# A change to a kernel

A Trainium2 kernel in raw Bass. Each change is traced through the code before it is run; then its result is given, and at the end why.

## The inputs

From the reference program:

~~~python
D_MODEL = 1024
BATCH = 1
SEQ = 256
DEPTH = 2
PLE_DIM = 256
FOX_HEADS = 8
FOX_HEAD_DIM = 64
FOX_WIDTH = FOX_HEADS * FOX_HEAD_DIM
Q_BLOCK = 128
POOL_WINDOWS = (2, 4, 8, 16)
POOL_GROUPS = 4
POOL_GROUP_DIM = 128
POOL_WIDTH = POOL_GROUPS * POOL_GROUP_DIM
GDN_HEADS = 4
GDN_HEAD_DIM = 128
GDN_WIDTH = GDN_HEADS * GDN_HEAD_DIM
GDN_CONV = 4
GDN_CHUNK = 64
N_BRANCHES = 3
IN_SPLITS = (3 * FOX_WIDTH, FOX_HEADS, POOL_WIDTH, 3 * GDN_WIDTH, GDN_HEADS, GDN_HEADS, GDN_WIDTH, N_BRANCHES * D_MODEL)
IN_WIDTH = sum(IN_SPLITS)
PEER_HEADS = 8
PEER_KEYS = 128
PEER_N_EXPERTS = PEER_KEYS * PEER_KEYS
PEER_QUERY_DIM = 256
PEER_HALF = PEER_QUERY_DIM // 2
PEER_TOPK = 16
PEER_TOKEN_BLOCK = 128
DEEPNORM_ALPHA = (2 * DEPTH) ** 0.25
DEEPNORM_BETA = (8 * DEPTH) ** -0.25
LN_EPS = 1e-5
RMS_EPS = 1e-6
L2_EPS = 1e-6
kernel_name = "hybrid_fox_pool_gdn_peer_deepnorm"
_drawn_inputs = setup_inputs
def setup_inputs(seed: int = 0) -> dict:
    key = jax.random.key(seed)
    ks = jax.random.split(key, 26)
    f32 = jnp.float32
    nrm = lambda k, shape, s: jax.random.normal(k, shape, f32) * s
    dt = jnp.exp(jax.random.uniform(ks[9], (DEPTH, GDN_HEADS), f32, math.log(1e-3), math.log(1e-1)))
    return {
        "x": nrm(ks[0], (BATCH, SEQ, D_MODEL), 1.0),
        "p": nrm(ks[1], (DEPTH, BATCH, SEQ, PLE_DIM), 1.0),
        "w_in": nrm(ks[2], (DEPTH, D_MODEL, IN_WIDTH), D_MODEL ** -0.5),
        "fox_fb": 3.0 + nrm(ks[3], (DEPTH, FOX_HEADS), 0.5),
        "pool_w": nrm(ks[4], (DEPTH, POOL_GROUPS, POOL_GROUP_DIM, POOL_GROUP_DIM), POOL_GROUP_DIM ** -0.5),
        "pool_scale": 1.0 + nrm(ks[5], (DEPTH, POOL_WIDTH), 0.1),
        "gdn_conv": nrm(ks[6], (DEPTH, GDN_CONV, 1, 3 * GDN_WIDTH), GDN_CONV ** -0.5),
        "gdn_a_log": jnp.log(jax.random.uniform(ks[7], (DEPTH, GDN_HEADS), f32, 1.0, 16.0)),
        "gdn_dt_bias": dt + jnp.log(-jnp.expm1(-dt)),
        "gdn_norm": 1.0 + nrm(ks[8], (DEPTH, GDN_HEAD_DIM), 0.05),
        "w_branch": nrm(ks[10], (DEPTH, N_BRANCHES, FOX_WIDTH, D_MODEL), FOX_WIDTH ** -0.5),
        "w_out": nrm(ks[11], (DEPTH, D_MODEL, D_MODEL), D_MODEL ** -0.5 * DEEPNORM_BETA),
        "ln1_g": 1.0 + nrm(ks[12], (DEPTH, D_MODEL), 0.05),
        "ln1_b": nrm(ks[13], (DEPTH, D_MODEL), 0.02),
        "peer_wq": nrm(ks[14], (DEPTH, D_MODEL, PEER_HEADS * PEER_QUERY_DIM), D_MODEL ** -0.5),
        "peer_k1": nrm(ks[15], (DEPTH, PEER_HEADS, PEER_KEYS, PEER_HALF), PEER_HALF ** -0.5),
        "peer_k2": nrm(ks[16], (DEPTH, PEER_HEADS, PEER_KEYS, PEER_HALF), PEER_HALF ** -0.5),
        "peer_u": nrm(ks[17], (DEPTH, PEER_N_EXPERTS, D_MODEL), D_MODEL ** -0.5),
        "peer_v": nrm(ks[18], (DEPTH, PEER_N_EXPERTS, D_MODEL), DEEPNORM_BETA),
        "ple_gate": nrm(ks[19], (DEPTH, D_MODEL, D_MODEL), D_MODEL ** -0.5),
        "ple_proj": nrm(ks[20], (DEPTH, PLE_DIM, D_MODEL), PLE_DIM ** -0.5 * DEEPNORM_BETA),
        "ln2_g": 1.0 + nrm(ks[21], (DEPTH, D_MODEL), 0.05),
        "ln2_b": nrm(ks[22], (DEPTH, D_MODEL), 0.02),
    }
def setup_inputs(seed=0):
    import zlib
    import numpy as np
    out = dict(_drawn_inputs(seed))
    spreads = {}
    factors = {}
    for name, (base, spread) in spreads.items():
        noise = np.random.default_rng([zlib.crc32(name.encode()), seed]).standard_normal(out[name].shape)
        drawn = base * np.exp(spread * noise) if base else spread * noise
        out[name] = __import__('jax').numpy.asarray(drawn.astype(out[name].dtype))
    for name, factor in factors.items():
        out[name] = (out[name] * factor).astype(out[name].dtype)
    return out
~~~

## The kernel

This version passes the check below. Parts that the changes do not touch are left out, as marked.

~~~python
from contextlib import ExitStack
import numpy as np
import concourse.bass as bass
from concourse import mybir
F32 = mybir.dt.float32
U32 = mybir.dt.uint32
ALU = mybir.AluOpType
ACT = mybir.ActivationFunctionType
AX_X = mybir.AxisListType.X
P = 128
D = 1024
KT = D // P
T = 256
NB = T // P
DEPTH = 2
PLE = 256
FH, FD = 8, 64
GH, GD = 4, 128
CHUNK = 64
WINDOWS = (2, 4, 8, 16)
CONV = 4
BW = 512
EH, KEYS, TOPK = 8, 128, 16
NE = KEYS * KEYS
ALPHA = (2 * DEPTH) ** 0.25
LN_EPS, RMS_EPS, L2_EPS = 1e-5, 1e-6, 1e-6
MASKED = -1e30
LEVELS = 6
CAND_RUNS = ((0, 1, 16), (1, 1, 8), (2, 1, 5), (3, 1, 4), (4, 1, 3), (5, 3, 2), (8, 8, 1))
NCAND = sum(n * w for _, n, w in CAND_RUNS)
U_POOL, U_GDN, U_Z, U_FQ, U_FK, U_FV, U_GATE, U_BR, U_OUT, U_WQ, U_KEYS, U_PLEG = 0, 1, 4, 5, 6, 7, 8, 14, 17, 19, 23, 24
UNITS = 26
UCOLS = 4096
WSLOTS = 3
C_ID, C_TRI, C_ONES, C_BTRI, C_AFTER, C_ZERO, C_CMASK, C_DMASK = (i * P for i in range(8))
C_LEV = 8 * P
C_BAND = C_LEV + LEVELS * P
C_IOTA = C_BAND + 3 * 4 * P
C_SIGN = C_IOTA + 64
NCONST = C_SIGN + 16
Q_CONV, Q_PSC, Q_NORM = 0, 48, 52
Q_BIAS, Q_ALOG = 56, 72
Q_WS = 80
Q_PW = Q_WS + KT * 16
Q_PT = Q_PW + 512
NPARAM = Q_PT + 2 * T
RING = 8
RANKS = EH * TOPK
def steps():
    s = [("hT", b, q) for b in range(2) for q in range(2)]
    s += [("small", 0), ("small", 1), ("pool", 0), ("pool", 1), ("softplus",)]
    s += [("gdn", 0, 0), ("gdn", 0, 1), ("cum", 0), ("cum", 1)]
    s += [("gdn", 1, 0), ("gdn", 1, 1), ("gbc", 0), ("gbc", 1)]
    s += [("gdn", 2, 0), ("gdn", 2, 1), ("pooled", 0), ("pooled", 1), ("z", 0), ("z", 1)]
    s += [("poolmix", 0), ("poolmix", 1)]
    s += [("tr", 0, 0), ("tr", 1, 0), ("tr", 2, 0), ("fq", 0), ("fq", 1)]
    s += [("t4", k, 0) for k in range(4)]
    s += [("tr", 0, 1), ("tr", 1, 1), ("tr", 2, 1), ("fk", 0), ("fk", 1)]
    s += [("t4", k, 1) for k in range(4)]
    s += [("lt", 0), ("at", 0), ("lt", 1), ("at", 1), ("fv", 0), ("fv", 1), ("t0", 0), ("t0", 1)]
    fox = []
    for b in range(2):
        for hp in range(4):
            fox.append(("fs", b, hp))
            if hp:
                fox += [("pt", b, hp - 1), ("fo", b, hp - 1)]
        fox += [("pt", b, 3), ("fo", b, 3), ("foT", b)]
    gates = [("gate", n, c, b) for n in range(3) for c in range(2) for b in range(2)]
    chain = []
    for lev in range(1, LEVELS):
        chain.append([("y", b, lev) for b in range(2)])
        chain.append([(k, b, lev) for b in range(2) for k in (("ty", "uy") if lev < LEVELS - 1 else ("uy",))])
    chain.append([("wT", 0), ("wT", 1)])
    for b in range(2):
        for c in range(2):
            chain.append([("vn", b, c)])
            chain.append([("o", b, c)] + ([("dS", b, c)] if (b, c) != (1, 1) else []))
        chain.append([("onorm", b)])
    fill = [fox[i:i + 3] for i in range(0, len(fox), 3)] + [[g] for g in gates]
    tail = [("oT", 0), ("oT", 1)]
    for i in range(max(len(chain), len(fill))):
        s += chain[i] if i < len(chain) else []
        s += fill[i] if i < len(fill) else []
    s += tail
    s += [("br", n, c, b) for n in range(3) for c in range(2) for b in range(2)]
    s += [("mT", b, q) for b in range(2) for q in range(2)]
    s += [("out", c, b) for c in range(2) for b in range(2)]
    s += [("ln1", 0), ("h1T", 0, 0), ("h1T", 0, 1), ("ln1", 1), ("h1T", 1, 0), ("h1T", 1, 1)]
    s += [("wq", u, p) for u in range(4) for p in range(2)]
    s += [("sc", 0, g) for g in range(4)] + [("sc", 1, g) for g in range(4)]
    s += [("topk", 0)]
    for c in range(2):
        s += [("pg", c, 0), ("pg", c, 1), ("pp", c, 0), ("pp", c, 1)]
    s += [("experts", 0), ("ln2", 0), ("topk", 1), ("experts", 1), ("ln2", 1)]
    return s
NO_BANK = {"softplus", "onorm", "ln1", "ln2", "topk", "experts"}
STEPS = steps()
FILLS = [s for s in STEPS if s[0] not in NO_BANK]
NBANK = 6
def build(nc, x, weights, params, lnrows, consts, experts, out):
    with ExitStack() as ctx:
        def sb(name, cols, dt=F32):
            return ctx.enter_context(nc.sbuf_tensor(name, [P, cols], dt))
        def sem(name):
            return ctx.enter_context(nc.semaphore(name))
        cst = sb("cst", NCONST)
# ... lines 107 to 109 left out
        hT = sb("hT", KT * T).rearrange("p (k t) -> p k t", k=KT)
        wring = sb("wring", WSLOTS * UCOLS).rearrange("p (s n) -> p s n", s=WSLOTS)
        arena = sb("arena", 28196)
        def at(off, n):
            return arena[:, off:off + n]
# ... lines 115 to 136 left out
        DT = at(25636, 1024).rearrange("p (b n) -> p b n", b=2)
# ... lines 138 to 144 left out
        scs = at(16384, 4096).rearrange("p (b l n) -> p b l n", b=2, l=16)
        base = at(20480, 2048).rearrange("p (b d) -> p b d", b=2)
        tv = at(22528, 256).rearrange("p (l k) -> p l k", l=16)
        tif = at(22784, 256).rearrange("p (l k) -> p l k", l=16)
        cand = at(23040, 400).rearrange("p (h c) -> p h c", h=8)
        candi = at(23440, 400).rearrange("p (h c) -> p h c", h=8)
        top = at(23840, 128).rearrange("p (h k) -> p h k", h=8)
        posf = at(23968, 128).rearrange("p (h k) -> p h k", h=8)
        eq = at(24096, 1600).rearrange("p (h k c) -> p h k c", h=2, k=16)
        idxf = at(25696, 128).rearrange("p (h k) -> p h k", h=8)
        texp = at(25824, 128).rearrange("p (h k) -> p h k", h=8)
        diag = at(25952, 512).rearrange("p (i n) -> p i n", i=4)
        tiu = sb("tiu", 256, U32)[:, :].rearrange("p (l k) -> p l k", l=16)
        posu = sb("posu", 128, U32)[:, :].rearrange("p (h k) -> p h k", h=8)
        idxu = sb("idxu", NB * RANKS, U32)
        stage = sb("stage", 16, U32)
        wts = sb("wts", NB * RANKS)
        wst, dots, gel = sb("wst", 16), sb("dots", 16), sb("gel", 16)
        tsum, trec = sb("tsum", 8), sb("trec", 8)
# ... lines 164 to 176 left out
        psum = ctx.enter_context(nc.psum_tensor("psum", [P, NBANK, 512], F32))
        acc = ctx.enter_context(nc.psum_tensor("acc", [P, D], F32))
# ... lines 179 to 183 left out
        after = cst[:, C_AFTER:C_AFTER + P]
# ... lines 185 to 187 left out
        def lev(i):
            return cst[:, C_LEV + i * P:C_LEV + (i + 1) * P]
        def band(kind, g):
            return cst[:, C_BAND + (4 * kind + g) * P:][:, 0:P]
        def heads(ap, n=GH):
            return ap.rearrange("p (h d) -> p h d", h=n)
        def over(ap, n):
            return ap.unsqueeze(2).broadcast_to([ap.shape[0], ap.shape[1], n])
        def each(ap, n):
            return ap.unsqueeze(1).broadcast_to([ap.shape[0], n, ap.shape[1]])
        consts_in, x_in, out_sent = sem("consts_in"), sem("x_in"), sem("out_sent")
        params_in, ln_in = sem("params_in"), sem("ln_in")
        unit_in = [sem(f"unit_in{i}") for i in range(WSLOTS)]
        unit_used = [sem(f"unit_used{i}") for i in range(WSLOTS)]
        bank_filled = [sem(f"bank_filled{i}") for i in range(NBANK)]
        bank_drained = [sem(f"bank_drained{i}") for i in range(NBANK)]
        dve_step, act_step, pe_step = sem("dve_step"), sem("act_step"), sem("pe_step")
# ... lines 205 to 212 left out
        top_ready, texp_ready, idx_ready = (sem(n) for n in ("top_ready", "texp_ready", "idx_ready"))
        slot_in = [sem(f"slot_in{i}") for i in range(RING)]
        idx_staged, wts_staged = sem("idx_staged"), sem("wts_staged")
        dot_ready, gelu_ready, diag_ready, row_used = (sem(n) for n in ("dot_ready", "gelu_ready", "diag_ready", "row_used"))
        acc_filled, acc_drained, base_ready = sem("acc_filled"), sem("acc_drained"), sem("base_ready")
        def place(L, step):
            n = L * len(FILLS) + FILLS.index(step)
            return n % NBANK, n // NBANK
        def bank(L, step):
            return psum[:, place(L, step)[0], :]
        def filled(L, step):
            b, use = place(L, step)
            return bank_filled[b], use + 1
        def drained(L, step):
            b, use = place(L, step)
            return bank_drained[b], use + 1
        def wt(L, u):
            return wring[:, (L * UNITS + u) % WSLOTS, :]
        block = ctx.enter_context(nc.Block())
        @block.sync
        def _(sp):
            sp.dma_start(cst[:, :], consts[:, :]).then_inc(consts_in, 16)
            for b in range(NB):
                sp.dma_start(h[:, b, :], x[b * P:(b + 1) * P, :]).then_inc(x_in, 16)
            full, rest = divmod(DEPTH * UNITS, WSLOTS)
            for s in range(WSLOTS):
                sp.dma_start(wring[:, s, :], weights[s]).then_inc(unit_in[s], 16)
            with sp.Fori(1, full) as r:
                for s in range(WSLOTS):
                    sp.wait_ge(unit_used[s], r)
                    sp.nop(nofuse=True)
                    sp.dma_start(wring[:, s, :], weights[bass.ds(r * WSLOTS + s, 1)].rearrange("a p n -> p (a n)")).then_inc(unit_in[s], 16)
            for s in range(rest):
                sp.wait_ge(unit_used[s], full)
                sp.dma_start(wring[:, s, :], weights[full * WSLOTS + s]).then_inc(unit_in[s], 16)
            for b in range(NB):
                sp.wait_ge(h2_ready, (DEPTH - 1) * NB + b + 1)
                sp.dma_start(out[b * P:(b + 1) * P, :], h[:, b, :]).then_inc(out_sent, 16)
            sp.wait_ge(out_sent, 16 * NB)
        @block.gpsimd
        def _(pool):
            pool.dma_start(par[:, :], params[0]).then_inc(params_in, 16)
            pool.dma_start(lnr[:, :], lnrows[0, 0]).then_inc(ln_in, 16)
            pool.sem_inc(row_used, RING)
            pool.wait_ge(consts_in, 16)
            for L in range(DEPTH):
                for step in STEPS:
                    kind = step[0]
                    if kind == "y" and step[2] < LEVELS - 1:
                        _, b, l = step
                        pool.wait_ge(*filled(L, step))
                        nc.gpsimd.tensor_tensor(heads(Xm[:, b, :]), heads(lt[:, b, :]), each(lev(l + 1), GH), ALU.mult).then_inc(x_ready, 1)
                    if kind == "topk" and step[1] == 0:
                        pool.wait_ge(h1_ready, NB * (L + 1))
                        pool.dma_start(lnr[:, :], lnrows[L, 1]).then_inc(ln_in, 16)
                    if kind == "experts":
                        b = step[1]
                        n0 = (L * NB + b) * RANKS
                        pool.wait_ge(idx_ready, L * NB + b + 1)
                        pool.wait_ge(*filled(L, ("sc", 1, 3)))
                        with pool.Fori(0, EH) as r:
                            for i in range(TOPK):
                                pool.wait_ge(row_used, r * TOPK + (n0 + i + 1))
                                pool.nop(nofuse=True)
                                if i % RING == 0:
                                    nc.gpsimd.tensor_copy(stage[:, i:i + RING], idxu[:, bass.ds(r * TOPK + (b * RANKS + i), RING)]).then_inc(idx_staged, 1)
                                    pool.wait_ge(idx_staged, r * 2 + ((L * NB + b) * 2 * EH + i // RING + 1))
                                    pool.nop(nofuse=True)
                                nc.gpsimd.indirect_dma_start(
                                    slots[:, i % RING, :], None, experts[:, :],
                                    bass.IndirectOffsetOnAxis(stage[:, i:i + 1], 0)).then_inc(slot_in[i % RING], 16)
                        if b == 0 and L + 1 < DEPTH:
                            pool.wait_ge(*filled(L, ("pp", 1, 1)))
                            pool.dma_start(par[:, :], params[L + 1]).then_inc(params_in, 16)
                    if kind == "ln2" and step[1] == 1 and L + 1 < DEPTH:
                        pool.wait_ge(h2_ready, NB * (L + 1))
                        pool.dma_start(lnr[:, :], lnrows[L + 1, 0]).then_inc(ln_in, 16)
        @block.tensor
        def _(pe):
# ... lines 292 to 294 left out
            def unit(L, u):
                n = L * UNITS + u
                pe.wait_ge(unit_in[n % WSLOTS], 16 * (n // WSLOTS + 1))
                return wt(L, u)
            def token_major(ps, w, src, b, kt, c0, width, step):
                for k in range(kt):
                    last = mm(ps[:, 0:width], src[:, k, b * P:(b + 1) * P], w[:, k * step + c0:k * step + c0 + width], start=k == 0, stop=k == kt - 1)
                return last
            def feature_major(ps, w, p):
                for i in range(2):
                    for k in range(KT):
                        last = mm(ps[:, i * T:(i + 1) * T], w[:, k * 512 + (2 * p + i) * P:][:, 0:P], hT[:, k, :], start=k == 0, stop=k == KT - 1)
                return last
            for L in range(DEPTH):
                for step in FILLS + [("experts", 0), ("experts", 1)]:
# ... lines 310 to 538 left out
                    elif kind == "pg":
                        _, c, b = step
                        last = token_major(ps, unit(L, U_PLEG + c), hT, b, KT, 0, 512, 512)
                        frees = U_PLEG + c if b else None
                    elif kind == "pp":
                        _, c, b = step
                        pT = par[:, Q_PT:Q_PT + 2 * T].rearrange("p (k t) -> p k t", k=2)
                        last = token_major(ps, wt(L, U_KEYS)[:, 2048:4096], pT, b, 2, c * 512, 512, D)
                        frees = U_KEYS if (b and c) else None
# ... lines 548 to 552 left out
        def _(act):
            AC = nc.scalar.activation
            links = [0]
            def link(ins):
                links[0] += 1
                ins.then_inc(act_step, 1)
                act.wait_ge(act_step, links[0])
            def inv_sqrt(dst, src, tmp, ready):
                link(AC(tmp, src, ACT.Ln))
                AC(dst, tmp, ACT.Exp, scale=-0.5).then_inc(ready, 1)
            act.wait_ge(consts_in, 16)
            for L in range(DEPTH):
                for step in STEPS:
# ... lines 566 to 584 left out
                    if kind == "topk":
                        act.wait_ge(top_ready, L * NB + step[1] + 1)
                        AC(texp, texp, ACT.Exp).then_inc(texp_ready, 1)
                        continue
                    if kind == "experts":
                        n0 = (L * NB + step[1]) * RANKS
                        with act.Fori(0, EH) as r:
# ... lines 592 to 595 left out
                        continue
# ... lines 597 to 699 left out
        def _(dve):
            TT, TS, STT, CP = nc.vector.tensor_tensor, nc.vector.tensor_scalar, nc.vector.scalar_tensor_tensor, nc.vector.tensor_copy
            links = [0]
            def link(ins):
                links[0] += 1
                ins.then_inc(dve_step, 1)
                dve.wait_ge(dve_step, links[0])
            def layer_norm(r, b, n):
                nc.vector.bn_stats(bst[:, 0:6], r[:, 0:512])
                link(nc.vector.bn_stats(bst[:, 6:12], r[:, 512:1024]))
                link(nc.vector.bn_aggr(mv[:, :], bst[:, :]))
                TS(mv[:, 1:2], mv[:, 1:2], LN_EPS, None, ALU.add).then_inc(var_ready, 1)
                dve.wait_ge(rstd_ready, n)
                link(TS(r, r, mv[:, 0:1], rstd[:, 0:1], ALU.subtract, ALU.mult))
                link(TT(r, r, lnr[:, 0:D], ALU.mult))
                return TT(h[:, b, :], r, lnr[:, D:2 * D], ALU.add)
            dve.sem_inc(diag_ready, 1)
            dve.wait_ge(consts_in, 16)
            for L in range(DEPTH):
                for step in STEPS:
# ... lines 720 to 770 left out
                    if kind == "topk":
                        b = step[1]
                        dve.wait_ge(*drained(L, ("sc", b, 3)))
                        for li in range(16):
                            last = nc.vector.max(tv[:, li, 0:8], scs[:, b, li, :])
                        link(last)
                        for li in range(16):
                            last = nc.vector.max_index(tiu[:, li, 0:8], tv[:, li, 0:8], scs[:, b, li, :])
                        link(last)
                        for li in range(16):
                            last = nc.vector.match_replace(scs[:, b, li, :], tv[:, li, 0:8], scs[:, b, li, :], -3e38)
                        link(last)
                        for li in range(16):
                            last = nc.vector.max(tv[:, li, 8:16], scs[:, b, li, :])
                        link(last)
                        for li in range(16):
                            last = nc.vector.max_index(tiu[:, li, 8:16], tv[:, li, 8:16], scs[:, b, li, :])
                        link(last)
                        link(CP(tif, tiu))
                        v2 = tv.rearrange("p (h s) k -> p h s k", s=2)
                        i2 = tif.rearrange("p (h s) k -> p h s k", s=2)
                        link(TS(i2[:, :, 0, :], i2[:, :, 0, :], float(KEYS), None, ALU.mult))
                        col = 0
                        for a, n, w in CAND_RUNS:
                            for dst, src in ((cand, v2), (candi, i2)):
                                if n == 1:
                                    o_ = dst[:, :, col:col + w]
                                    i0 = src[:, :, 0, a:a + 1].broadcast_to([P, 8, w])
                                    i1 = src[:, :, 1, 0:w]
                                else:
                                    o_ = dst[:, :, col:col + n * w].rearrange("p h (n w) -> p h n w", n=n)
                                    i0 = src[:, :, 0, a:a + n].unsqueeze(3).broadcast_to([P, 8, n, w])
                                    i1 = src[:, :, 1, 0:w].unsqueeze(2).broadcast_to([P, 8, n, w])
                                last = TT(o_, i0, i1, ALU.add)
                            col += n * w
                        link(last)
                        for hd in range(EH):
                            last = nc.vector.max(top[:, hd, 0:8], cand[:, hd, :])
                        link(last)
                        for hd in range(EH):
                            last = nc.vector.max_index(posu[:, hd, 0:8], top[:, hd, 0:8], cand[:, hd, :])
                        link(last)
                        for hd in range(EH):
                            last = nc.vector.match_replace(cand[:, hd, :], top[:, hd, 0:8], cand[:, hd, :], -3e38)
                        link(last)
                        for hd in range(EH):
                            last = nc.vector.max(top[:, hd, 8:16], cand[:, hd, :])
                        link(last)
                        for hd in range(EH):
                            last = nc.vector.max_index(posu[:, hd, 8:16], top[:, hd, 8:16], cand[:, hd, :])
                        link(last)
                        TT(texp, top, over(top[:, :, 0], TOPK), ALU.subtract).then_inc(top_ready, 1)
                        link(CP(posf, posu))
                        for h2 in range(0, EH, 2):
                            places = cst[:, C_IOTA:C_IOTA + NCAND].unsqueeze(1).unsqueeze(1).broadcast_to([P, 2, 16, NCAND])
                            link(TT(eq, places, posf[:, h2:h2 + 2, :].unsqueeze(3).broadcast_to([P, 2, 16, NCAND]), ALU.is_equal))
                            link(TT(eq, eq, candi[:, h2:h2 + 2, :].unsqueeze(2).broadcast_to([P, 2, 16, NCAND]), ALU.mult))
                            link(nc.vector.tensor_reduce(idxf[:, h2:h2 + 2, :], eq, AX_X, ALU.add))
                        link(TS(idxu[:, b * RANKS:(b + 1) * RANKS].rearrange("p (h k) -> p h k", h=8), idxf, float(L * NE), None, ALU.add))
                        dve.wait_ge(texp_ready, L * NB + b + 1)
                        link(nc.vector.tensor_reduce(tsum[:, :], texp, AX_X, ALU.add))
                        link(nc.vector.reciprocal(trec[:, :], tsum[:, :]))
                        TT(wts[:, b * RANKS:(b + 1) * RANKS].rearrange("p (h k) -> p h k", h=8), texp, over(trec[:, :], TOPK), ALU.mult).then_inc(idx_ready, 1)
                        continue
                    if kind == "experts":
                        b = step[1]
                        n0 = (L * NB + b) * RANKS
                        r0 = (L * NB + b) * EH
                        dve.wait_ge(idx_ready, L * NB + b + 1)
                        with dve.Fori(0, EH) as r:
                            dve.wait_ge(diag_ready, r * TOPK + (n0 + 1))
                            dve.nop(nofuse=True)
                            CP(wst[:, :], wts[:, bass.ds(r * TOPK + b * RANKS, TOPK)]).then_inc(wts_staged, 1)
                            for i in range(TOPK + 2):
                                if i < TOPK:
                                    s = i % RING
                                    dve.wait_ge(slot_in[s], r * 32 + (n0 // RING + i // RING + 1) * 16)
                                    dve.nop(nofuse=True)
                                    nc.vector.tensor_tensor_reduce(slots[:, s, 0:D], slots[:, s, 0:D], h[:, b, :], 1.0, 0.0, ALU.mult, ALU.add, dots[:, i:i + 1]).then_inc(dot_ready, 1)
                                if i >= 2:
                                    j = i - 2
                                    if j == 0:
                                        dve.wait_ge(wts_staged, r + (r0 + 1))
                                    dve.wait_ge(gelu_ready, r * TOPK + (n0 + j + 1))
                                    dve.wait_ge(row_used, r * TOPK + (n0 + j + RING - 3))
                                    dve.nop(nofuse=True)
                                    TS(diag[:, j % 4, :], ident, gel[:, j:j + 1], wst[:, j:j + 1], ALU.mult, ALU.mult).then_inc(diag_ready, 1)
                        continue
                    if kind in NO_BANK:
# ... lines 860 to 1019 left out
        for kind, (rb, tb) in enumerate(((0, 0), (0, 1), (1, 1))):
# ... lines 1021 to 1027 left out
def k_tiles(w):
    k, n = w.shape
    return w.reshape(k // P, P, n).transpose(1, 0, 2).reshape(P, -1)
def kernel(x, p, w_in, fox_fb, pool_w, pool_scale, gdn_conv, gdn_a_log, gdn_dt_bias, gdn_norm, w_branch, w_out,
# ... lines 1032 to 1035 left out
        ln1_g, ln1_b, peer_wq, peer_k1, peer_k2, peer_u, peer_v, ple_gate, ple_proj, ln2_g, ln2_b = (
            np.asarray(a) for a in (x, p, w_in, fox_fb, pool_w, pool_scale, gdn_conv, gdn_a_log, gdn_dt_bias, gdn_norm,
                                    w_branch, w_out, ln1_g, ln1_b, peer_wq, peer_k1, peer_k2, peer_u, peer_v, ple_gate,
                                    ple_proj, ln2_g, ln2_b))
# ... lines 1040 to 1047 left out
    units = np.empty((DEPTH * UNITS, P, UCOLS), np.float32)
    params = np.zeros((DEPTH, P, NPARAM), np.float32)
    lnrows = np.empty((DEPTH, 2, P, 2 * D), np.float32)
    for L in range(DEPTH):
        u = units[L * UNITS:(L + 1) * UNITS]
# ... lines 1053 to 1056 left out
        for c in range(2):
            u[U_OUT + c] = k_tiles(w_out[L][:, c * BW:(c + 1) * BW])
            u[U_PLEG + c] = k_tiles(ple_gate[L][:, c * BW:(c + 1) * BW])
        for c in range(4):
            u[U_WQ + c] = k_tiles(peer_wq[L][:, c * BW:(c + 1) * BW])
        keys = np.stack([peer_k1[L], peer_k2[L]], 1)
        u[U_KEYS][:, 0:2048] = keys.transpose(3, 0, 1, 2).reshape(P, -1)
        u[U_KEYS][:, 2048:4096] = k_tiles(ple_proj[L])
# ... lines 1065 to 1077 left out
    experts = np.concatenate([peer_u.reshape(DEPTH * NE, D), peer_v.reshape(DEPTH * NE, D)], 1)
# ... lines 1079 to 1081 left out
    args = [nc.dram_tensor(n + "_dram", a.shape, F32, kind="ExternalInput").ap() for n, a in arrays.items()]
    out = nc.dram_tensor("out_dram", (T, D), F32, kind="ExternalOutput").ap()
# ... lines 1084 to 1087 left out
~~~

## The check

Each version is built for the chip and then run in the instruction-level simulator with its race detector on. The run must end, and the outputs must be finite and agree with the reference within bounds. A version can fail by a data race, a semaphore race, a deadlock, NaN or inf, wrong values, a read of memory that it has not written, or a refusal by the build. The simulator fills memory that was never written with NaN and refuses most reads of bytes that still belong to an earlier tile.

## Change 1, to the kernel above

~~~diff
--- before.py
+++ after.py
@@ -28,8 +28,12 @@
 LEVELS = 6
 CAND_RUNS = ((0, 1, 16), (1, 1, 8), (2, 1, 5), (3, 1, 4), (4, 1, 3), (5, 3, 2), (8, 8, 1))
 NCAND = sum(n * w for _, n, w in CAND_RUNS)
-U_POOL, U_GDN, U_Z, U_FQ, U_FK, U_FV, U_GATE, U_BR, U_OUT, U_WQ, U_KEYS, U_PLEG = 0, 1, 4, 5, 6, 7, 8, 14, 17, 19, 23, 24
-UNITS = 26
+U_POOL, U_GDN, U_Z, U_FQ, U_FK, U_FV, U_GATE, U_BR, U_OUT = 0, 1, 4, 5, 6, 7, 8, 14, 17
+U_PLE, U_WQ, U_KEYS, U_PLE1 = 19, 22, 26, 27
+UNITS = 29
+KINDS = 26
+M_PLE, M_WQ = 19, 22
+UNIT_KIND = [*range(26), M_PLE + 2, M_PLE, M_PLE + 1]
 UCOLS = 4096
 WSLOTS = 3
 C_ID, C_TRI, C_ONES, C_BTRI, C_AFTER, C_ZERO, C_CMASK, C_DMASK = (i * P for i in range(8))
@@ -46,6 +50,7 @@
 NPARAM = Q_PT + 2 * T
 RING = 8
 RANKS = EH * TOPK
+SELECT_LINKS = 20
 def steps():
     s = [("hT", b, q) for b in range(2) for q in range(2)]
     s += [("small", 0), ("small", 1), ("pool", 0), ("pool", 1), ("softplus",)]
@@ -84,16 +89,15 @@
     s += tail
     s += [("br", n, c, b) for n in range(3) for c in range(2) for b in range(2)]
     s += [("mT", b, q) for b in range(2) for q in range(2)]
-    s += [("out", c, b) for c in range(2) for b in range(2)]
-    s += [("ln1", 0), ("h1T", 0, 0), ("h1T", 0, 1), ("ln1", 1), ("h1T", 1, 0), ("h1T", 1, 1)]
+    s += [("out", c, b) for b in range(2) for c in range(2)]
+    s += [("ln1", 0), ("h1T", 0, 0), ("h1T", 0, 1)]
+    s += [("pg", 0, 0), ("pg", 1, 0), ("ln1", 1), ("pp", 0, 0), ("pp", 1, 0), ("h1T", 1, 0), ("h1T", 1, 1)]
     s += [("wq", u, p) for u in range(4) for p in range(2)]
     s += [("sc", 0, g) for g in range(4)] + [("sc", 1, g) for g in range(4)]
-    s += [("topk", 0)]
-    for c in range(2):
-        s += [("pg", c, 0), ("pg", c, 1), ("pp", c, 0), ("pp", c, 1)]
-    s += [("experts", 0), ("ln2", 0), ("topk", 1), ("experts", 1), ("ln2", 1)]
+    s += [("select",), ("pg", 0, 1), ("pg", 1, 1), ("pp", 0, 1), ("pp", 1, 1)]
+    s += [("experts", 0), ("ln2", 0), ("experts", 1), ("ln2", 1)]
     return s
-NO_BANK = {"softplus", "onorm", "ln1", "ln2", "topk", "experts"}
+NO_BANK = {"softplus", "onorm", "ln1", "ln2", "select", "experts"}
 STEPS = steps()
 FILLS = [s for s in STEPS if s[0] not in NO_BANK]
 NBANK = 6
@@ -142,25 +146,23 @@
         rr = at(14336, 2048).rearrange("p (b d) -> p b d", b=2)
         slots = at(0, RING * 2 * D).rearrange("p (s n) -> p s n", s=RING)
         qpT = at(12288, 4096).rearrange("p (k t) -> p k t", k=16)
-        scs = at(16384, 4096).rearrange("p (b l n) -> p b l n", b=2, l=16)
+        scs_flat = at(16384, 4096)
+        scs = scs_flat.rearrange("p (b l n) -> p b l n", b=2, l=16)
         base = at(20480, 2048).rearrange("p (b d) -> p b d", b=2)
-        tv = at(22528, 256).rearrange("p (l k) -> p l k", l=16)
-        tif = at(22784, 256).rearrange("p (l k) -> p l k", l=16)
-        cand = at(23040, 400).rearrange("p (h c) -> p h c", h=8)
-        candi = at(23440, 400).rearrange("p (h c) -> p h c", h=8)
-        top = at(23840, 128).rearrange("p (h k) -> p h k", h=8)
-        posf = at(23968, 128).rearrange("p (h k) -> p h k", h=8)
-        eq = at(24096, 1600).rearrange("p (h k c) -> p h k c", h=2, k=16)
-        idxf = at(25696, 128).rearrange("p (h k) -> p h k", h=8)
-        texp = at(25824, 128).rearrange("p (h k) -> p h k", h=8)
+        sl = at(22528, 256).rearrange("p (s n) -> p s n", s=2)
+        tv = at(22784, 32).rearrange("p (s k) -> p s k", s=2)
+        tif = at(22816, 32).rearrange("p (s k) -> p s k", s=2)
+        cand, candi = at(22848, NCAND), at(22912, NCAND)
+        top, posf, idxf, texp = (at(22976 + 16 * i, 16) for i in range(4))
+        eq = at(23040, TOPK * NCAND).rearrange("p (k c) -> p k c", k=TOPK)
         diag = at(25952, 512).rearrange("p (i n) -> p i n", i=4)
-        tiu = sb("tiu", 256, U32)[:, :].rearrange("p (l k) -> p l k", l=16)
-        posu = sb("posu", 128, U32)[:, :].rearrange("p (h k) -> p h k", h=8)
+        tiu = sb("tiu", 32, U32)[:, :].rearrange("p (s k) -> p s k", s=2)
+        posu = sb("posu", TOPK, U32)
         idxu = sb("idxu", NB * RANKS, U32)
         stage = sb("stage", 16, U32)
         wts = sb("wts", NB * RANKS)
         wst, dots, gel = sb("wst", 16), sb("dots", 16), sb("gel", 16)
-        tsum, trec = sb("tsum", 8), sb("trec", 8)
+        tsum, trec = sb("tsum", 1), sb("trec", 1)
         sm = sb("sm", 32)[:, :].rearrange("p (b n) -> p b n", b=2)
         spy, spe, spu, spl, spz, spd = (sb(f"sp{i}", 24)[:, :].rearrange("p (b n) -> p b n", b=2) for i in range(6))
         logs = sb("logs", 24)[:, :].rearrange("p (b n) -> p b n", b=2)
@@ -231,20 +233,13 @@
         block = ctx.enter_context(nc.Block())
         @block.sync
         def _(sp):
-            sp.dma_start(cst[:, :], consts[:, :]).then_inc(consts_in, 16)
             for b in range(NB):
                 sp.dma_start(h[:, b, :], x[b * P:(b + 1) * P, :]).then_inc(x_in, 16)
-            full, rest = divmod(DEPTH * UNITS, WSLOTS)
-            for s in range(WSLOTS):
-                sp.dma_start(wring[:, s, :], weights[s]).then_inc(unit_in[s], 16)
-            with sp.Fori(1, full) as r:
-                for s in range(WSLOTS):
-                    sp.wait_ge(unit_used[s], r)
-                    sp.nop(nofuse=True)
-                    sp.dma_start(wring[:, s, :], weights[bass.ds(r * WSLOTS + s, 1)].rearrange("a p n -> p (a n)")).then_inc(unit_in[s], 16)
-            for s in range(rest):
-                sp.wait_ge(unit_used[s], full)
-                sp.dma_start(wring[:, s, :], weights[full * WSLOTS + s]).then_inc(unit_in[s], 16)
+            sp.dma_start(cst[:, :], consts[:, :]).then_inc(consts_in, 16)
+            for n in range(DEPTH * UNITS):
+                if n >= WSLOTS:
+                    sp.wait_ge(unit_used[n % WSLOTS], n // WSLOTS)
+                sp.dma_start(wring[:, n % WSLOTS, :], weights[n // UNITS * KINDS + UNIT_KIND[n % UNITS]]).then_inc(unit_in[n % WSLOTS], 16)
             for b in range(NB):
                 sp.wait_ge(h2_ready, (DEPTH - 1) * NB + b + 1)
                 sp.dma_start(out[b * P:(b + 1) * P, :], h[:, b, :]).then_inc(out_sent, 16)
@@ -262,18 +257,20 @@
                         _, b, l = step
                         pool.wait_ge(*filled(L, step))
                         nc.gpsimd.tensor_tensor(heads(Xm[:, b, :]), heads(lt[:, b, :]), each(lev(l + 1), GH), ALU.mult).then_inc(x_ready, 1)
-                    if kind == "topk" and step[1] == 0:
+                    if kind == "select":
                         pool.wait_ge(h1_ready, NB * (L + 1))
                         pool.dma_start(lnr[:, :], lnrows[L, 1]).then_inc(ln_in, 16)
                     if kind == "experts":
                         b = step[1]
                         n0 = (L * NB + b) * RANKS
-                        pool.wait_ge(idx_ready, L * NB + b + 1)
                         pool.wait_ge(*filled(L, ("sc", 1, 3)))
                         with pool.Fori(0, EH) as r:
                             for i in range(TOPK):
                                 pool.wait_ge(row_used, r * TOPK + (n0 + i + 1))
                                 pool.nop(nofuse=True)
+                                if i == 0:
+                                    pool.wait_ge(idx_ready, r + ((L * NB + b) * EH + 1))
+                                    pool.nop(nofuse=True)
                                 if i % RING == 0:
                                     nc.gpsimd.tensor_copy(stage[:, i:i + RING], idxu[:, bass.ds(r * TOPK + (b * RANKS + i), RING)]).then_inc(idx_staged, 1)
                                     pool.wait_ge(idx_staged, r * 2 + ((L * NB + b) * 2 * EH + i // RING + 1))
@@ -538,13 +535,15 @@
                             last = mm(ps[:, j * P:(j + 1) * P], qpT[:, li, b * P:(b + 1) * P], w[:, li * P:(li + 1) * P], start=True, stop=True)
                     elif kind == "pg":
                         _, c, b = step
-                        last = token_major(ps, unit(L, U_PLEG + c), hT, b, KT, 0, 512, 512)
-                        frees = U_PLEG + c if b else None
+                        u = (U_PLE1 if b else U_PLE) + c
+                        last = token_major(ps, unit(L, u), hT, b, KT, 0, 512, 512)
+                        frees = u
                     elif kind == "pp":
                         _, c, b = step
                         pT = par[:, Q_PT:Q_PT + 2 * T].rearrange("p (k t) -> p k t", k=2)
-                        last = token_major(ps, wt(L, U_KEYS)[:, 2048:4096], pT, b, 2, c * 512, 512, D)
-                        frees = U_KEYS if (b and c) else None
+                        u = U_KEYS if b else U_PLE + 2
+                        last = token_major(ps, unit(L, u)[:, 2048:4096], pT, b, 2, c * 512, 512, D)
+                        frees = u if c else None
                     last.then_inc(bank_filled[bk], 1)
                     if frees is not None:
                         pe.wait_ge(bank_filled[bk], use + 1)
@@ -582,17 +581,26 @@
                         act.wait_ge(oss_ready, L * NB + b + 1)
                         inv_sqrt(ors[:, b, :], oss[:, b, :], oss[:, b, :], ors_ready)
                         continue
-                    if kind == "topk":
-                        act.wait_ge(top_ready, L * NB + step[1] + 1)
+                    if kind == "select":
+                        act.wait_ge(top_ready, L * 2 * EH + 1)
                         AC(texp, texp, ACT.Exp).then_inc(texp_ready, 1)
                         continue
                     if kind == "experts":
                         n0 = (L * NB + step[1]) * RANKS
-                        with act.Fori(0, EH) as r:
+                        g0 = (L * NB + step[1]) * EH
+                        def head(r, more):
                             for i in range(TOPK):
                                 act.wait_ge(dot_ready, r * TOPK + (n0 + i + 1))
                                 act.nop(nofuse=True)
                                 AC(gel[:, i:i + 1], dots[:, i:i + 1], ACT.Gelu).then_inc(gelu_ready, 1)
+                                if i == 12 and more:
+                                    act.wait_ge(top_ready, r + (g0 + 2))
+                                    act.nop(nofuse=True)
+                                    AC(texp, texp, ACT.Exp).then_inc(texp_ready, 1)
+                        with act.Fori(0, EH - step[1]) as r:
+                            head(r, True)
+                        if step[1]:
+                            head(EH - 1, False)
                         continue
                     ps = bank(L, step)
                     bk, use = place(L, step)
@@ -700,10 +708,68 @@
         def _(dve):
             TT, TS, STT, CP = nc.vector.tensor_tensor, nc.vector.tensor_scalar, nc.vector.scalar_tensor_tensor, nc.vector.tensor_copy
             links = [0]
-            def link(ins):
+            def link(ins, r=None):
                 links[0] += 1
                 ins.then_inc(dve_step, 1)
-                dve.wait_ge(dve_step, links[0])
+                dve.wait_ge(dve_step, links[0] if r is None else r * SELECT_LINKS + links[0])
+                if r is not None:
+                    dve.nop(nofuse=True)
+            def select_head(L, g, r=None):
+                link(CP(sl, scs_flat[:, bass.ds(g * 2 * KEYS, 2 * KEYS)].rearrange("p (s n) -> p s n", s=2)), r)
+                for s in range(2):
+                    last = nc.vector.max(tv[:, s, 0:8], sl[:, s, :])
+                link(last, r)
+                yield
+                for s in range(2):
+                    last = nc.vector.max_index(tiu[:, s, 0:8], tv[:, s, 0:8], sl[:, s, :])
+                link(last, r)
+                yield
+                for s in range(2):
+                    last = nc.vector.match_replace(sl[:, s, :], tv[:, s, 0:8], sl[:, s, :], -3e38)
+                link(last, r)
+                yield
+                for s in range(2):
+                    last = nc.vector.max(tv[:, s, 8:16], sl[:, s, :])
+                link(last, r)
+                yield
+                for s in range(2):
+                    last = nc.vector.max_index(tiu[:, s, 8:16], tv[:, s, 8:16], sl[:, s, :])
+                link(last, r)
+                link(CP(tif, tiu), r)
+                link(TS(tif[:, 0, :], tif[:, 0, :], float(KEYS), None, ALU.mult), r)
+                yield
+                col = 0
+                for a, n, w in CAND_RUNS:
+                    for dst, src in ((cand, tv), (candi, tif)):
+                        o_ = dst[:, col:col + n * w].rearrange("p (n w) -> p n w", n=n)
+                        last = TT(o_, over(src[:, 0, a:a + n], w), each(src[:, 1, 0:w], n), ALU.add)
+                    col += n * w
+                link(last, r)
+                yield
+                link(nc.vector.max(top[:, 0:8], cand), r)
+                yield
+                link(nc.vector.max_index(posu[:, 0:8], top[:, 0:8], cand), r)
+                yield
+                link(nc.vector.match_replace(cand, top[:, 0:8], cand, -3e38), r)
+                yield
+                link(nc.vector.max(top[:, 8:16], cand), r)
+                TS(texp, top, top[:, 0:1], None, ALU.subtract).then_inc(top_ready, 1)
+                link(nc.vector.max_index(posu[:, 8:16], top[:, 8:16], cand), r)
+                yield
+                link(CP(posf, posu[:, :]), r)
+                link(TT(eq, each(cst[:, C_IOTA:C_IOTA + NCAND], TOPK), over(posf, NCAND), ALU.is_equal), r)
+                yield
+                link(TT(eq, eq, each(candi, TOPK), ALU.mult), r)
+                yield
+                link(nc.vector.tensor_reduce(idxf, eq, AX_X, ALU.add), r)
+                yield
+                TS(idxu[:, bass.ds(g * TOPK, TOPK)], idxf, float(L * NE), None, ALU.add)
+                n = L * 2 * EH + g + 1
+                dve.wait_ge(texp_ready, n)
+                dve.nop(nofuse=True)
+                link(nc.vector.tensor_reduce(tsum[:, :], texp, AX_X, ALU.add), r)
+                link(nc.vector.reciprocal(trec[:, :], tsum[:, :]), r)
+                TS(wts[:, bass.ds(g * TOPK, TOPK)], texp, trec[:, 0:1], None, ALU.mult).then_inc(idx_ready, 1)
             def layer_norm(r, b, n):
                 nc.vector.bn_stats(bst[:, 0:6], r[:, 0:512])
                 link(nc.vector.bn_stats(bst[:, 6:12], r[:, 512:1024]))
@@ -768,93 +834,46 @@
                         dve.wait_ge(acc_drained, L * NB + b + 1)
                         layer_norm(base[:, b, :], b, L * 4 + 2 + b + 1).then_inc(h2_ready, 1)
                         continue
-                    if kind == "topk":
-                        b = step[1]
-                        dve.wait_ge(*drained(L, ("sc", b, 3)))
-                        for li in range(16):
-                            last = nc.vector.max(tv[:, li, 0:8], scs[:, b, li, :])
-                        link(last)
-                        for li in range(16):
-                            last = nc.vector.max_index(tiu[:, li, 0:8], tv[:, li, 0:8], scs[:, b, li, :])
-                        link(last)
-                        for li in range(16):
-                            last = nc.vector.match_replace(scs[:, b, li, :], tv[:, li, 0:8], scs[:, b, li, :], -3e38)
-                        link(last)
-                        for li in range(16):
-                            last = nc.vector.max(tv[:, li, 8:16], scs[:, b, li, :])
-                        link(last)
-                        for li in range(16):
-                            last = nc.vector.max_index(tiu[:, li, 8:16], tv[:, li, 8:16], scs[:, b, li, :])
-                        link(last)
-                        link(CP(tif, tiu))
-                        v2 = tv.rearrange("p (h s) k -> p h s k", s=2)
-                        i2 = tif.rearrange("p (h s) k -> p h s k", s=2)
-                        link(TS(i2[:, :, 0, :], i2[:, :, 0, :], float(KEYS), None, ALU.mult))
-                        col = 0
-                        for a, n, w in CAND_RUNS:
-                            for dst, src in ((cand, v2), (candi, i2)):
-                                if n == 1:
-                                    o_ = dst[:, :, col:col + w]
-                                    i0 = src[:, :, 0, a:a + 1].broadcast_to([P, 8, w])
-                                    i1 = src[:, :, 1, 0:w]
-                                else:
-                                    o_ = dst[:, :, col:col + n * w].rearrange("p h (n w) -> p h n w", n=n)
-                                    i0 = src[:, :, 0, a:a + n].unsqueeze(3).broadcast_to([P, 8, n, w])
-                                    i1 = src[:, :, 1, 0:w].unsqueeze(2).broadcast_to([P, 8, n, w])
-                                last = TT(o_, i0, i1, ALU.add)
-                            col += n * w
-                        link(last)
-                        for hd in range(EH):
-                            last = nc.vector.max(top[:, hd, 0:8], cand[:, hd, :])
-                        link(last)
-                        for hd in range(EH):
-                            last = nc.vector.max_index(posu[:, hd, 0:8], top[:, hd, 0:8], cand[:, hd, :])
-                        link(last)
-                        for hd in range(EH):
-                            last = nc.vector.match_replace(cand[:, hd, :], top[:, hd, 0:8], cand[:, hd, :], -3e38)
-                        link(last)
-                        for hd in range(EH):
-                            last = nc.vector.max(top[:, hd, 8:16], cand[:, hd, :])
-                        link(last)
-                        for hd in range(EH):
-                            last = nc.vector.max_index(posu[:, hd, 8:16], top[:, hd, 8:16], cand[:, hd, :])
-                        link(last)
-                        TT(texp, top, over(top[:, :, 0], TOPK), ALU.subtract).then_inc(top_ready, 1)
-                        link(CP(posf, posu))
-                        for h2 in range(0, EH, 2):
-                            places = cst[:, C_IOTA:C_IOTA + NCAND].unsqueeze(1).unsqueeze(1).broadcast_to([P, 2, 16, NCAND])
-                            link(TT(eq, places, posf[:, h2:h2 + 2, :].unsqueeze(3).broadcast_to([P, 2, 16, NCAND]), ALU.is_equal))
-                            link(TT(eq, eq, candi[:, h2:h2 + 2, :].unsqueeze(2).broadcast_to([P, 2, 16, NCAND]), ALU.mult))
-                            link(nc.vector.tensor_reduce(idxf[:, h2:h2 + 2, :], eq, AX_X, ALU.add))
-                        link(TS(idxu[:, b * RANKS:(b + 1) * RANKS].rearrange("p (h k) -> p h k", h=8), idxf, float(L * NE), None, ALU.add))
-                        dve.wait_ge(texp_ready, L * NB + b + 1)
-                        link(nc.vector.tensor_reduce(tsum[:, :], texp, AX_X, ALU.add))
-                        link(nc.vector.reciprocal(trec[:, :], tsum[:, :]))
-                        TT(wts[:, b * RANKS:(b + 1) * RANKS].rearrange("p (h k) -> p h k", h=8), texp, over(trec[:, :], TOPK), ALU.mult).then_inc(idx_ready, 1)
+                    if kind == "select":
+                        dve.wait_ge(*drained(L, ("sc", 1, 3)))
+                        n = links[0]
+                        for _ in select_head(L, 0):
+                            pass
+                        assert links[0] - n == SELECT_LINKS
                         continue
                     if kind == "experts":
                         b = step[1]
                         n0 = (L * NB + b) * RANKS
-                        r0 = (L * NB + b) * EH
-                        dve.wait_ge(idx_ready, L * NB + b + 1)
-                        with dve.Fori(0, EH) as r:
+                        g0 = (L * NB + b) * EH
+                        def head(r, more, looped):
                             dve.wait_ge(diag_ready, r * TOPK + (n0 + 1))
+                            dve.wait_ge(idx_ready, r + (g0 + 1))
                             dve.nop(nofuse=True)
                             CP(wst[:, :], wts[:, bass.ds(r * TOPK + b * RANKS, TOPK)]).then_inc(wts_staged, 1)
+                            choose = select_head(L, r + (b * EH + 1), r if looped else None) if more else iter(())
                             for i in range(TOPK + 2):
                                 if i < TOPK:
                                     s = i % RING
                                     dve.wait_ge(slot_in[s], r * 32 + (n0 // RING + i // RING + 1) * 16)
                                     dve.nop(nofuse=True)
                                     nc.vector.tensor_tensor_reduce(slots[:, s, 0:D], slots[:, s, 0:D], h[:, b, :], 1.0, 0.0, ALU.mult, ALU.add, dots[:, i:i + 1]).then_inc(dot_ready, 1)
+                                    next(choose, None)
                                 if i >= 2:
                                     j = i - 2
                                     if j == 0:
-                                        dve.wait_ge(wts_staged, r + (r0 + 1))
+                                        dve.wait_ge(wts_staged, r + (g0 + 1))
                                     dve.wait_ge(gelu_ready, r * TOPK + (n0 + j + 1))
                                     dve.wait_ge(row_used, r * TOPK + (n0 + j + RING - 3))
                                     dve.nop(nofuse=True)
                                     TS(diag[:, j % 4, :], ident, gel[:, j:j + 1], wst[:, j:j + 1], ALU.mult, ALU.mult).then_inc(diag_ready, 1)
+                            for _ in choose:
+                                pass
+                        turns = EH - b
+                        with dve.Fori(0, turns) as r:
+                            head(r, True, True)
+                        links[0] += SELECT_LINKS * (turns - 1)
+                        if b:
+                            head(EH - 1, False, False)
                         continue
                     if kind in NO_BANK:
                         continue
@@ -1045,23 +1064,23 @@
     o_z = o_a + GH
     o_gate = o_z + BW
     starts = [o_pool, o_gdn, o_gdn + BW, o_gdn + 2 * BW, o_z, 0, BW, 2 * BW] + [o_gate + i * BW for i in range(6)]
-    units = np.empty((DEPTH * UNITS, P, UCOLS), np.float32)
+    units = np.empty((DEPTH * KINDS, P, UCOLS), np.float32)
     params = np.zeros((DEPTH, P, NPARAM), np.float32)
     lnrows = np.empty((DEPTH, 2, P, 2 * D), np.float32)
     for L in range(DEPTH):
-        u = units[L * UNITS:(L + 1) * UNITS]
+        u = units[L * KINDS:(L + 1) * KINDS]
         for i, s in enumerate(starts):
             u[i] = k_tiles(w_in[L][:, s:s + BW])
         for n in range(3):
             u[U_BR + n] = k_tiles(w_branch[L, n])
         for c in range(2):
             u[U_OUT + c] = k_tiles(w_out[L][:, c * BW:(c + 1) * BW])
-            u[U_PLEG + c] = k_tiles(ple_gate[L][:, c * BW:(c + 1) * BW])
+            u[M_PLE + c] = k_tiles(ple_gate[L][:, c * BW:(c + 1) * BW])
         for c in range(4):
-            u[U_WQ + c] = k_tiles(peer_wq[L][:, c * BW:(c + 1) * BW])
+            u[M_WQ + c] = k_tiles(peer_wq[L][:, c * BW:(c + 1) * BW])
         keys = np.stack([peer_k1[L], peer_k2[L]], 1)
-        u[U_KEYS][:, 0:2048] = keys.transpose(3, 0, 1, 2).reshape(P, -1)
-        u[U_KEYS][:, 2048:4096] = k_tiles(ple_proj[L])
+        u[M_PLE + 2][:, 0:2048] = keys.transpose(3, 0, 1, 2).reshape(P, -1)
+        u[M_PLE + 2][:, 2048:4096] = k_tiles(ple_proj[L])
         q = params[L]
         q[:, Q_CONV:Q_CONV + 48] = gdn_conv[L][:, 0, :].reshape(CONV, 12, P).transpose(2, 1, 0).reshape(P, 48)
         q[:, Q_PSC:Q_PSC + 4] = pool_scale[L].reshape(4, P).T
~~~

### Trace

1. Hunks in order.
 - Constants: `UNITS` goes from 26 to 29, with `U_PLE, U_WQ, U_KEYS, U_PLE1 = 19, 22, 26, 27`, `KINDS = 26`, `UNIT_KIND` and `SELECT_LINKS = 20`.
 - `steps()`: `out` runs b outermost. `pg`/`pp` of block 0 move up to just after `("h1T", 0, 1)`. `topk` becomes one `select`.
 - Arena: single-head `sl`, `tv`, `tif`, `cand`, `eq` and so on, with smaller `tiu`, `posu`, `tsum`, `trec`.
 - SP: x before the constants, weight loop unrolled.
 - Pool: `idx_ready` waited per head.
 - PE: `pg`/`pp` change units and frees.
 - ACT: Exp of `texp` inside the experts loop.
 - DVE: `select_head` generator interleaved with the expert dots.
 - Host: packing by `KINDS`.

2. Weight ring. `UNIT_KIND` maps units 19, 20, 21 to kinds 19, 20, 21 (gate, gate, keys+proj), 22..25 to the wq kinds, 26 to 21, 27 to 19 and 28 to 20. The host fills `M_PLE + c`, `M_PLE + 2` and `M_WQ + c` to match. Order of use is 17, 18 (both held through `out`), 19, 20, 21, 22..25, 26 (held), 27, 28. At most three are live. Load n=29 goes to slot 2 and waits `unit_used[2] >= 9`, which is met when unit 26 is freed by `pp` with c=1, b=1. Frees of 27 and 28 come earlier but belong to slots 0 and 1. The last unit, n=57, has a `unit_in` target of 16*20. The ring closes.

3. Link count in `select_head`: sl 1, max 2, index 3, replace 4, max 5, index 6, tif 7, times KEYS 8, cand 9, max 10, index 11, replace 12, max 13, index 14, posf 15, is_equal 16, mult 17, reduce 18, tsum 19, trec 20. This equals `SELECT_LINKS`. Trip r waits `r * 20 + links[0]`. After the loop `links[0] += 20 * (turns - 1)` restores the count: 8 trips give 160, 7 trips give 140. No other link stands in the loop body.

4. Head numbering. Block 0, r=0 chooses g=1; r=3 chooses 4; r=7 chooses 8, the first head of block 1. Block 1 has 7 turns, g=9..15, then `head(EH - 1, False, False)`. The offset g*256 in `scs_flat` equals b*2048 + h*256, which agrees with the old `(h s)` lists. All sixteen heads are chosen once per layer.

5. Can DVE and ACT wait on each other? `top_ready` is raised in the segment run by the tenth `next`, at i=9. ACT waits for it after Gelu 12, which needs only the dot of i=12. DVE waits `texp_ready` in the fourteenth segment, at i=13. Values: block 0, r=0 gives ACT `top_ready >= 16L+2`, DVE `texp_ready >= 16L+2`. Block 1, r=6 gives 16L+16 on both. No cycle.

6. Pool waits `idx_ready >= r + (L*NB+b)*8 + 1`. Head r+1 is published in trip r at i=13, and rows 14 and 15 of trip r were releasable once rows 6 and 7 were used. `idxu` is written before two linked instructions and then the increment on `wts`, so the copy into `stage` finds it complete. No deadlock here.

7. Shapes: NCAND = 16+8+5+4+3+6+8 = 50. `eq` takes 800 columns, 23040 to 23840, below `diag` at 25952. `candi` ends at 22962 and `top` begins at 22976. `over(src[:, 0, a:a+n], w)` and `each(src[:, 1, 0:w], n)` are both [P, n, w]. The operands are SBUF and legal for VectorE.

8. Now the moved read. The list is `("ln1", 0), ("h1T", 0, 0), ("h1T", 0, 1)`, then `("pg", 0, 0), ("pg", 1, 0)`. The `pg` branch runs `token_major(ps, unit(L, u), hT, b, KT, 0, 512, 512)`, reading `hT[:, k, 0:128]` for all eight k. The h1T steps fill PSUM banks, and per the Trainium skill's PSUM page TensorE writes only PSUM, so a drain on another engine must carry them to `hT`. What makes PE wait for that drain?

9. Printed waits: `unit(L, u)` waits only `unit_in`. `token_major` waits nothing. The `pg` branch is printed whole and has no wait. After `last`, `bank_filled` is waited for the PE's own fill when `frees` is set. Six fills before `pg(0,0)` in the new order stands `out(0,0)`, so a bank-reuse wait, if the unseen head of the loop holds one, names the drain of `out(0,0)`, not of h1T.

10. Was this covered before? Formerly `pg` came after `wq` and `sc`. `wq` reads all of `hT` through `feature_major`, so any wait standing with `wq` also covered `pg`. Now `pg(0,0)` and `pg(1,0)` run before `wq`, and `("h1T", 1, 0)` follows them. A wait in `wq` can no longer protect them. No hunk adds a wait by block. The architecture page says the engines meet only through semaphores, so PE order does not order the copies into `hT`.

11. The lines before the branches on PE (310 to 538) are left out. A wait there keyed by block could close the gap; one that names all of h1T for `pg` would hang, since h1T of block 1 is later on PE. Neither is visible.

12. Drains of `pg` and `pp` on ACT and DVE are also left out. The order within a layer changes from c-outer to b-outer, so a scratch for the gate indexed by b alone, or a counter by `c * 2 + b`, would break. `filled`/`drained` look counts up by step name and follow the new order. The use in those lines is unseen.

13. Remaining places. `par` is reloaded after `filled(L, ("pp", 1, 1))`, still its last reader. `lnr` is reloaded after `h1_ready >= NB*(L+1)`, which ln1 of both blocks precedes. h1T of block 1 writes columns 128..255 of `hT`, disjoint from the block 0 `pg` reads.

14. Weighing. The selection, its counters and the ring hold by hand. The one place that no printed line closes is the read of `hT[:, :, 0:128]` by `pg` of block 0 right after the h1T fills: an unordered read against the drain's write, met in layer 0. The forecast is a data race there, with real doubt because the PE loop head is unseen; wrong order in the unseen gate drains ranks behind it.

Verdict before the run: it fails with a data race (chance of passing: 41 in 100).

### Result

The version failed with a data race.

~~~text
RaceCondition: Single-core race (core 0)
WRITE(hT) without proper synchronization with prior op READ(hT) which is PE instruction #844, but this WRITE is only synchronized with PE instructions through #839.
Prior Instruction I-2055 :  PE Matmult wait:S[unit_in1]>=112 out=[dt.float32@psum_set+1536:[[3072, 128], [1, 512]]] in=[dt.float32@wring_set+4096:[[12288, 128], [1, 512]], dt.float32@hT_set:[[2048, 128], [1, 128]]] start_tensor_calc=True stop_tensor_calc=False tile_size=(128, 128) tile_position=(0, 0) 
Current Instruction I-4573 : ACT Activation wait:S[bank_filled1]>=26 out=[dt.float32@hT_set:[[2048, 128], [256, 4], [1, 128]]] in=[dt.float32@psum_set+512:[[3072, 128], [1, 512]], 0, 1, 0] func=ActivationFunctionType.Copy  update:S[bank_drained1]++1
~~~

## Trying a fix

Steps 8 to 10 found it. PE #844, with `unit_in1` >= 112, is layer 0's `("pg", 0, 0)`; the ACT write, waiting `bank_filled1` >= 26, drains `("h1T", 0, 0)`, whose fill ends at #839. PE needs both block 0 drains before this read.

~~~diff
--- before.py
+++ after.py
@@ -536,4 +536,7 @@
                     elif kind == "pg":
                         _, c, b = step
+                        if b == 0 and c == 0:
+                            for q in range(2):
+                                pe.wait_ge(*drained(L, ("h1T", 0, q)))
                         u = (U_PLE1 if b else U_PLE) + c
                         last = token_major(ps, unit(L, u), hT, b, KT, 0, 512, 512)
~~~

Both `h1T` fills and their drains precede `pg` in the step list, so the waits close the read of all eight k slices without a cycle. `pg(1, 0)` follows on PE, and block 1 stays behind `wq`. No count or space changes. The remaining risk is a fault hidden behind this one: the left-out drains of `out`, `pg` and `pp` now run in a different block order, and their scratch and links are unseen. Chance of passing: 72 in 100.

The patched version passed the check.

The patched version passed the check, though it was not run on a chip. Waiting on both block 0 drains cures the fault: `pg` gives up only starting beside them, an order its data needs. That the reads of block 1 are safe behind `wq` rests on a wait in left-out lines; the patch adds none for them.

## Why change 1 failed

The deciding rule, that engines synchronise only through semaphores, is the Trainium skill's (The Big Picture). In the passing kernel the `pg` lines stood after `wq`, whose `feature_major` reads all of `hT`; the wait that protected them is likely in left-out lines at or before `wq`. A chip would be harmed too: `pg` could multiply the old `hT`; not run there.

The trace in hindsight. Steps 8 to 10 decided it. The recount agrees on 20 links, `unit_used[2] >= 9`, 50 candidates, the `top_ready` values 16L+2 and 16L+16, and `out(0,0)` six fills before `pg(0,0)`.

Step 10 could only suppose that a wait in left-out lines at `wq` had covered `pg`; that no wait covers it in its new place does not depend on this. Step 11 left open a wait at the PE loop head; the result shows that none covers this read. Step 12's doubt about the gate drains concerns unseen lines; the patched version keeps the same order of steps, and its run found no fault there.

To carry over. When a step that reads a shared buffer moves to an earlier place, check which wait ordered it behind the buffer's writer, and whether that wait, or another that gives the same order, still comes first on the reading engine.
